# A change to a kernel

A Trainium2 kernel in raw Bass for eight cores. Each change is traced through the code before it is run; then its result is given, and at the end why.

## The inputs

From the reference program:

~~~python
D_MODEL = 1024
BATCH = 1
SEQ = 1024
DEPTH = 1
DEC_BATCH = 8
DEC_SEQ = 1
PAST_LEN = 2048
PAGE_SIZE = 128
SSM_EXPAND = 2
D_INNER = SSM_EXPAND * D_MODEL
SSM_HEAD_DIM = 64
SSM_HEADS = D_INNER // SSM_HEAD_DIM
SSM_GROUPS = 4
SSM_HPG = SSM_HEADS // SSM_GROUPS
D_STATE = 128
CONV_W = 4
CONV_DIM = D_INNER + 2 * SSM_GROUPS * D_STATE
SSD_CHUNK = 128
SB_HEAD_DIM = 64
SB_HEADS = D_MODEL // SB_HEAD_DIM
SB_KV_HEADS = 4
SB_REP = SB_HEADS // SB_KV_HEADS
SB_Q_BLOCK = 128
SB_SCALE = SB_HEAD_DIM ** -0.5
SB_BIAS_INIT = -7.0
D_FF = 4 * D_MODEL
DEEPNORM_ALPHA = (2.0 * DEPTH) ** 0.25
DEEPNORM_BETA = (8.0 * DEPTH) ** -0.25
LN_EPS = 1e-5
RMS_EPS = 1e-5
IN_SIZES = (D_INNER, CONV_DIM, SSM_HEADS, SB_HEADS * SB_HEAD_DIM,
            SB_KV_HEADS * SB_HEAD_DIM, SB_KV_HEADS * SB_HEAD_DIM, 2 * D_MODEL)
IN_DIM = sum(IN_SIZES)
IN_SPLITS = tuple(int(s) for s in np.cumsum(IN_SIZES)[:-1])
kernel_name = "hybrid_ssd_stickbreak_deepnorm_step"
~~~

The reference program's inputs, by name, type and shape, before any split over the cores:

~~~text
x_prompt: float32 [1, 1024, 1024]
x_sample: float32 [8, 1, 1024]
cache_k: float32 [1, 160, 128, 4, 64]
cache_v: float32 [1, 160, 128, 4, 64]
state_ssm: float32 [1, 8, 32, 64, 128]
state_conv: float32 [1, 8, 3, 3072]
page_table: int32 [8, 16]
w_in: float32 [1, 1024, 8736]
conv_w: float32 [1, 4, 3072]
conv_b: float32 [1, 3072]
dt_bias: float32 [1, 32]
a_log: float32 [1, 32]
d_skip: float32 [1, 32]
ssm_norm_w: float32 [1, 2048]
w_ssm_br: float32 [1, 2048, 1024]
w_attn_br: float32 [1, 1024, 1024]
sb_logit_bias: float32 [1, 16]
w_out: float32 [1, 1024, 1024]
ln1_g: float32 [1, 1024]
ln1_b: float32 [1, 1024]
w_up: float32 [1, 1024, 4096]
w_down: float32 [1, 4096, 1024]
ln2_g: float32 [1, 1024]
ln2_b: float32 [1, 1024]
~~~

## The kernel

This version passes the check below. Parts that the changes do not touch are left out, as marked.

~~~python
from contextlib import ExitStack
import numpy as np
import concourse.bass as bass
from concourse import mybir
F32 = mybir.dt.float32
F32R = mybir.dt.float32r
I32 = mybir.dt.int32
ACT = mybir.ActivationFunctionType
ALU = mybir.AluOpType
AX_X = mybir.AxisListType.X
NCORES = 8
D = 1024
SEQ = 1024
NDEC = 8
KT = D // 128
OWN = SEQ // NCORES
OWN0 = SEQ - OWN
NT = SEQ + 2
W = OWN + 1
NCH = SEQ // 128
HALF = NCH // 2
D_INNER = 2048
XT = D_INNER // 128
HEADS = 32
GROUPS = 4
CONV_DIM = D_INNER + 2 * GROUPS * 128
CT = CONV_DIM // 128
# ... lines 28 to 39 left out
NPIECE = NT // 3
PIECES = [(n * NPIECE, (n + 1) * NPIECE) for n in range(3)]
RAWLEN = 3 + SEQ + 4
ACCLEN = RAWLEN - 3
CW = 4 + W
RAWC = 3 + OWN + 4
ACCC = RAWC - 3
NTAIL = 7
U_DT = 0
U_B = U_DT + 1
U_Q = U_B + GROUPS
U_K = U_Q + KT
U_V = U_K + 2
U_C = U_V + 2
U_SLOT = U_C + GROUPS
U_GATE = U_SLOT + 2 * XT
# ... lines 56 to 58 left out
U_UP = U_OUT + KT
U_DOWN = U_UP + UPT
N_UNIT = U_DOWN + 4 * KT
SPLIT = ([U_DT] + [U_B + n for n in range(GROUPS)] + [U_K, U_K + 1, U_V, U_V + 1]
# ... lines 63 to 68 stand in the diff
OBANKS = 5
CENTRE = ((0, 1), (1, 2), (2, 4), (4, 6), (6, 8))
C_ID, C_TRI, C_KEEP, C_FAR, C_ONE, C_LIVE, C_ROW = 0, 128, 256, 384, 512, 640, 650
C_SEL, C_SELJ, C_LATER, C_FOLD, C_END = 651, 779, 795, 923, 939
def build(nc):
    def din(name, shape, dt=F32):
        return nc.dram_tensor(name, shape, dt, kind="ExternalInput").ap()
# ... lines 76 to 81 stand in the diff
    convp_in = din("convp", [128, CT, 8])
    headp_in = din("headp", [HEADS, 2])
    colp_in = din("colp", [128, 3 * 16 + 4 * KT])
    sbd_in = din("sbd", [128, 1])
    pages_in = din("pages", [128, PAGES], I32)
    cache_k = din("cache_k", [N_POOL * 128, 256])
    cache_v = din("cache_v", [N_POOL * 128, 256])
    h0_in = din("h0", [128, XT, 128])
    y_out = dout("y", [128, KT, W])
    kv_out = dout("kv", [128, 4, W])
    hl_out = dout("hl", [XT, 128, 128])
    tail_out = dout("tail", [128, CT, NTAIL])
    hd_out = dout("hd", [128, XT, 128])
    cum_scr = nc.dram_tensor("cum_scr", [HEADS, OWN], F32, kind="Internal").ap()
    with ExitStack() as ctx:
# ... lines 97 to 103 left out
        xh = sb("xh", [128, KT, NT], F32R)
        xl = sb("xl", [128, KT, NT], F32R)
        late = nc.alloc_sbuf_tensor_at("late", [128, 2 * KT * NT], F32, offset=x_at)
        xo = sb("xo", [128, KT, CW])
        ring = sb("ring", [128, RING, KT, 128])
# ... lines 109 to 130 left out
        raw = sb("raw", [128, RAWLEN + 1])
# ... lines 132 to 140 left out
        tail = sb("tail_sb", [128, CT, NTAIL])
        y1 = sb("y1", [128, 2, W])
        sqacc = sb("sqacc", [128, W])
        t2 = sb("t2", [128, W])
        small = sb("small", [128, 64])
        PS = ctx.enter_context(nc.psum_tensor("PS", [128, 8, 512], F32))
# ... lines 147 to 169 left out
        CE = cut(big, 1024, 2, 2, 128)
# ... lines 171 to 195 left out
        s_w = [sem(f"s_w{n}") for n in range(RING + MORE)]
        s_cst, s_convp, s_par = sem("s_cst"), sem("s_convp"), sem("s_par")
        s_own, s_xo = sem("s_own"), sem("s_xo")
        s_xh, s_xl, s_wh, s_wl = sem("s_xh"), sem("s_xl"), sem("s_wh"), sem("s_wl")
        s_ptab, s_pidx = sem("s_ptab"), sem("s_pidx")
        s_kpg, s_vpg = sem("s_kpg"), sem("s_vpg")
        s_cumw, s_out = sem("s_cumw"), sem("s_out")
        s_h0in, s_hdo = [sem(f"s_h0in{n}") for n in range(4)], [sem(f"s_hdo{n}") for n in range(4)]
        s_kh, s_kl, s_qh, s_ql = sem("s_kh"), sem("s_kl"), sem("s_qh"), sem("s_ql")
        s_cumr = [sem("s_cumr0"), sem("s_cumr1")]
        s_hlo = sem("s_hlo")
        s_unit = sem("s_unit")
        s_raw, s_conv, s_silu, s_tail = sem("s_raw"), sem("s_conv"), sem("s_silu"), sem("s_tail")
        s_rawc, s_convc, s_siluc = sem("s_rawc"), sem("s_convc"), sem("s_siluc")
        s_init = sem("s_init")
# ... lines 211 to 216 left out
        s_wdT, s_wdc, s_od, s_odc = sem("s_wdT"), sem("s_wdc"), sem("s_od"), sem("s_odc")
        s_vtr, s_vtok = sem("s_vtr"), sem("s_vtok")
        s_cb, s_cbm, s_diag, s_bc, s_bcc = sem("s_cb"), sem("s_cbm"), sem("s_diag"), sem("s_bc"), sem("s_bcc")
# ... lines 220 to 224 left out
        s_wtr, s_wtc, s_pv, s_pvc = sem("s_wtr"), sem("s_wtc"), sem("s_pv"), sem("s_pvc")
        s_xtr, s_xw, s_st, s_hl, s_hl1 = sem("s_xtr"), sem("s_xw"), sem("s_st"), sem("s_hl"), sem("s_hl1")
        s_y, s_y1, s_pd, s_ydm, s_yd, s_h = sem("s_y"), sem("s_y1"), sem("s_pd"), sem("s_ydm"), sem("s_yd"), sem("s_h")
# ... lines 228 to 235 left out
        place, loads, before = [], [], []
        for u in range(N_UNIT):
            n = (u - U_GATE) % len(s_w)
            further = u >= U_GATE and n >= RING
            at = n if further else (U_GATE + n if u >= U_GATE else u) % RING
# ... lines 241 to 244 left out
        def tile_at(u):
            return ring[:, place[u]] if place[u] < RING else more[place[u] - RING]
# ... lines 247 to 259 left out
        def _(sp):
            def load(u):
                old = before[u]
                if old in SPLIT and place[u] < RING:
                    sp.wait_ge(s_wl, SPLIT.index(old) + 1)
# ... lines 265 to 274 stand in the diff
            sp.dma_start(convp[:, :, :], convp_in).then_inc(s_convp, 16)
            load(2)
# ... lines 277 to 285 stand in the diff
                    sp.dma_start(kv_out[:, 2:4, :], vT[:, :, OWN0:OWN0 + W]).then_inc(s_out, 16)
            sp.wait_ge(s_tail, CT)
            sp.dma_start(tail_out, tail[:, :, :]).then_inc(s_out, 16)
            for lo in range(0, KT, 2):
                hi = lo + 2
                sp.wait_ge(*normed(1, hi - 2))
                sp.wait_ge(*normed(1, hi - 1))
                sp.dma_start(y_out[:, lo:hi, :], res[:, lo:hi, :]).then_inc(s_out, 16)
            sp.wait_ge(s_out, 16 * 7)
            for n in range(4):
                sp.wait_ge(s_hdo[n], 16 * (XT // 4))
            sp.wait_ge(s_hlo, 16 * XT)
        @block.tensor
        def _(pe):
            mm, tr = nc.tensor.matmul, nc.tensor.transpose
            def passes(out, place, k, hi, lo, start, stop):
                w_hi, w_lo = wh[:, place, k, :], wl[:, place, k, :]
# ... lines 303 to 319 stand in the diff
                        op.then_inc(s_unit, 1)
                    for f in between:
                        f(i)
# ... lines 323 to 325 left out
            def own_tokens(u, out, before=0):
                w = weights(u)
                for k in range(KT):
                    op = mm(out, w[:, k, :], xo[:, k, 4 - before:CW], start=(k == 0), stop=(k == KT - 1))
                op.then_inc(s_unit, 1)
            def turn_tokens(src, b0):
# ... lines 332 to 345 stand in the diff
            pe.wait_ge(s_raw, 1)
            all_tokens(U_B + 2, 3)
            turn_b(1)
            pe.wait_ge(s_raw, 2)
            all_tokens(U_B + 3, 0)
            turn_b(2)
            pe.wait_ge(s_raw, 3)
            pe.wait_ge(s_xo, 16)
# ... lines 354 to 359 left out
            def turn_dt():
# ... lines 361 to 364 left out
                tr(PS[:, 6, 256:288], dtr[:, OWN0:SEQ], ident[0:HEADS, 0:HEADS])
                tr(PS[:, 6, 288:320], dtu[:, 0:OWN], ident[0:HEADS, 0:HEADS])
                for n in range(2):
                    op = mm(PS[:, 6, 320 + 16 * n:336 + 16 * n], sel, dtl[:, 16 * n:16 * n + 16], start=True, stop=True)
                op.then_inc(s_dtT, 1)
            def key_scores(c):
                pe.wait_ge(s_kst, 4 * c + 4)
                for jb in range(4):
                    op = mm(PS[32 * jb:32 * jb + 32, 3, :], qbd[:, c, :], kst[:, jb, :], start=(c == 0), stop=(c == 1))
# ... lines 374 to 401 left out
            mm(PS[:, 7, 0:1], later, ld[:, 0:1], start=True, stop=True).then_inc(s_later, 1)
# ... lines 403 to 417 left out
            for n in range(GROUPS):
                if n == 3:
                    pe.wait_ge(s_rawc, 1)
                own_tokens(U_C + n, PS[:, n % 3, 0:CW], 4)
                if n == 0:
                    pe.wait_ge(s_odv, 1)
                    for c in range(2):
                        op = mm(PS[:, 7, 256 + 16 * c:272 + 16 * c], odv[:, 128 * c:128 * c + 128], fold, start=True, stop=True)
                    op.then_inc(s_odt, 1)
            pe.wait_ge(s_odc, 4)
            turn_tokens(vT[:, 0, :], 6).then_inc(s_vtr, 1)
            Y, PV, SIN, SOWN = (PS[:, 7, 128 * n:128 * n + 128] for n in range(4))
            def out_y(t):
                pe.wait_ge(s_M, t + 1)
                pe.wait_ge(s_CE, t + 1)
                pe.wait_ge(s_hl, t + 1)
                if t:
                    pe.wait_ge(s_y1, t)
                y = [PS[64 * h:64 * h + 64, 7, 0:128] for h in range(2)]
                for h in range(2):
                    mm(y[h], xdt[:, t % 2, 64 * h:64 * h + 64], M[:, t % 2, h, :], start=True, stop=False)
                for h in range(2):
                    op = mm(y[h], hst[:, t % 2, 64 * h:64 * h + 64], CE[:, t % 2, h, :], start=False, stop=True)
                op.then_inc(s_y, 1)
            def turn_weights(t):
                pe.wait_ge(s_we, t + 1)
                turn_tokens(zb, 5).then_inc(s_wtr, 1)
# ... lines 445 to 454 stand in the diff
                        op = mm(PS[64 * k:64 * k + 64, 7, 128:256], vtok[:, HALF * half + kb, 64 * kv:64 * kv + 64],
                                wts[:, 512 * k + 128 * kb:512 * k + 128 * kb + 128], start=(kb == 0), stop=(kb == HALF - 1))
                op.then_inc(s_pv, 1)
            def scores(t):
                n, half = t // 2, 1 - t % 2
                if t:
                    pe.wait_ge(s_ab, t)
                else:
                    pe.wait_ge(s_vtok, 2)
                pe.wait_ge(s_ql, n + 1)
                pe.wait_ge(s_kl, n // 4 + 1)
                keys = slice(512 * half, 512 * half + 512)
                for i, (a, b) in enumerate(((0, 0), (0, 1), (1, 0))):
                    for k in range(2):
                        rows = slice(64 * k, 64 * k + 64)
                        op = mm(PS[:, 3 + k, :], qsplit[rows, a, :], ksplit[rows, b, keys], start=(i == 0), stop=(i == 2))
                op.then_inc(s_sc, 1)
            def turn_x(t):
                pe.wait_ge(s_silu, GROUPS + t + 1)
                pe.wait_ge(s_wtc, t + 1)
                turn_tokens(xs, 5).then_inc(s_xtr, 1)
            def state(t):
# ... lines 477 to 482 stand in the diff
                op.then_inc(s_st, 1)
            def slot_zero_b0():
                turn_tokens(vT[:, 1, :], 3).then_inc(s_vtr, 1)
            def slot_zero_b1():
                pe.wait_ge(s_siluc, GROUPS)
                pe.wait_ge(s_vtok, 1)
                for g in range(GROUPS):
                    op = mm(PS[:, 7, 128 * g:128 * g + 128], bown[:, g, 0:OWN], cown[:, g, 0:OWN], start=True, stop=True)
# ... lines 491 to 493 left out
                for n in range(2 * GROUPS):
                    op = mm(PS[:, 5 + n // 4, 128 * (n % 4):128 * (n % 4) + 128], ones, diag[:, n, :], start=True, stop=True)
                op.then_inc(s_bc, 1)
            for t in range(XT):
                u = U_SLOT + 2 * t
                if t == 0:
                    pe.wait_ge(s_kv, 4)
                elif t == 1:
                    pe.wait_ge(s_bcc, 1)
                else:
# ... lines 504 to 523 stand in the diff
                else:
                    pe.wait_ge(s_rawc, GROUPS)
                all_tokens(u + 1, 0, [between])
                if t:
                    state(t - 1)
            def out_units(o, us, src, ready=None):
                if o >= OBANKS:
                    pe.wait_ge(*evacuated(o - OBANKS))
                for n, u in enumerate(us):
                    w = weights(u)
                    for k in range(KT):
# ... lines 535 to 537 left out
                        op = mm(PS[:, o % OBANKS, 0:W], w[:, k, :], src[:, i, :], start=(i == 0),
                                stop=(i == KT * len(us) - 1))
                    op.then_inc(s_unit, 1)
            last = XT - 1
            for n in range(2 * KT):
                if n == 0:
                    pe.wait_ge(s_raw, GROUPS + XT)
                if n == 3:
# ... lines 546 to 556 stand in the diff
                if n == 9:
                    out_y(last)
            pe.wait_ge(s_pvc, XT)
            for n in range(KT):
                out_units(O_ATT + n, [U_ATT + n], aT)
                if n == 3:
                    pe.wait_ge(s_h, 4 * XT)
                    mm(PS[:, 6, 0:W], ones, sqacc[:, :], start=True, stop=True).then_inc(s_rms, 1)
            for n in range(KT):
                out_units(O_SSM + n, [U_SSM + 2 * n, U_SSM + 2 * n + 1], hT)
            def mean(l, o):
                pe.wait_ge(s_acc, 5 * l + 5)
                mm(PS[:, 6, 0:W], ones, racc, start=True, stop=False)
                for n in (KT - 2, KT - 1):
                    pe.wait_ge(*evacuated(o + n))
                    op = mm(PS[:, 6, 0:W], ones, res[:, n, :], start=False, stop=(n == KT - 1))
                op.then_inc(s_mean, 1)
            def variance(l):
                for c, (lo, hi) in enumerate(CENTRE):
                    pe.wait_ge(s_sqs, len(CENTRE) * l + c + 1)
                    for n in range(lo, hi):
                        op = mm(PS[:, 7, 0:W], ones, sqs[:, n, :], start=(n == 0), stop=(n == KT - 1))
# ... lines 579 to 594 left out
        def _(act):
            def fn(out, in_, f, **kw):
                return nc.scalar.activation(out, in_, f, **kw)
            def split_w(u):
                i = SPLIT.index(u)
                act.wait_ge(*loaded(u))
                if i >= SETS:
                    act.wait_ge(s_unit, SPLIT[i - SETS] + 1)
                nc.scalar.copy(wh[:, i % SETS], tile_at(u)).then_inc(s_wh, 1)
            def split_x(k):
                act.wait_ge(s_x[k], 16)
                nc.scalar.copy(xh[:, k, :], xin[k]).then_inc(s_xh, 1)
            def keep_raw(i, ct, b0):
                if i:
                    act.wait_ge(s_conv, 4 * i)
                    act.wait_ge(s_tail, i if i <= GROUPS else i + GROUPS)
                nc.scalar.copy(raw[:, 3:3 + 2 * NPIECE].rearrange("p (a b) -> p a b", a=2), PS[:, b0:b0 + 2, 0:NPIECE])
                nc.scalar.copy(raw[:, 3 + 2 * NPIECE:3 + SEQ], PS[:, b0 + 2, 0:SEQ - 2 * NPIECE])
                nc.scalar.copy(raw[:, 3 + SEQ:6 + SEQ], convp[:, ct, 5:8])
                nc.scalar.copy(raw[:, RAWLEN - 1:RAWLEN], PS[:, b0 + 2, SEQ - 2 * NPIECE:SEQ + 1 - 2 * NPIECE]).then_inc(s_raw, 1)
            def conv_silu(i, own):
                act.wait_ge(s_conv, 4 * i + 4)
                fn(own[:, 0:OWN], xs[:, OWN0:SEQ], ACT.Silu)
                fn(own[:, OWN:OWN + 1], xs[:, ACCLEN - 1:ACCLEN], ACT.Silu).then_inc(s_own, 1)
                act.wait_ge(s_own, i + 1)
                fn(xs[:, :], xs[:, :], ACT.Silu).then_inc(s_silu, 1)
            def keep_all(n, dst, b0):
                act.wait_ge(s_unit, U_K + n + 1)
                nc.scalar.copy(dst.rearrange("p (a b) -> p a b", a=3), PS[:, b0:b0 + 3, 0:NPIECE]).then_inc(s_kv, 1)
            act.wait_ge(s_w[0], 16)
# ... lines 625 to 633 stand in the diff
            split_w(U_B + 1)
            act.wait_ge(s_unit, U_B + 1)
            keep_raw(0, 16, 3)
            split_w(U_B + 2)
# ... lines 638 to 642 left out
            act.wait_ge(s_unit, U_B + 2)
            keep_raw(1, 17, 0)
            split_w(U_B + 3)
# ... lines 646 to 652 left out
            act.wait_ge(s_unit, U_B + 3)
            keep_raw(2, 18, 3)
            act.wait_ge(s_dt, 11)
            fn(dte[:, 0:OWN0], dtv[:, 1:OWN0 + 1], ACT.Exp).then_inc(s_dta, 1)
            fn(dte[:, OWN0:SEQ], dtu[:, 0:OWN], ACT.Exp, bias=dtu[:, OWN - 1:OWN], scale=-1.0).then_inc(s_dta, 1)
            fn(dtl[:, SEQ:SEQ + 1], dtl[:, SEQ:SEQ + 1], ACT.Exp).then_inc(s_dta, 1)
            conv_silu(2, bown[:, 2, :])
            act.wait_ge(s_unit, U_B + 4)
            keep_raw(3, 19, 0)
            def keep_q(n):
                act.wait_ge(s_unit, U_Q + n + 1)
                nc.scalar.copy(qT[:, n, :], PS[:, 3 + n % 3, 0:W]).then_inc(s_qev, 1)
# ... lines 665 to 672 left out
            act.wait_ge(s_cumw, 16)
# ... lines 674 to 690 left out
            for n in range(GROUPS):
                act.wait_ge(s_unit, U_C + n + 1)
                nc.scalar.copy(rawc[:, n, 0:3 + OWN], PS[:, n % 3, 1:4 + OWN])
                nc.scalar.copy(rawc[:, n, 3 + OWN:6 + OWN], convp[:, 20 + n, 5:8])
                nc.scalar.copy(rawc[:, n, RAWC - 1:RAWC], PS[:, n % 3, 4 + OWN:5 + OWN]).then_inc(s_rawc, 1)
# ... lines 696 to 703 left out
            def attention_softplus(t):
                n = t // 2
                act.wait_ge(s_sc, t + 1)
                if t == 0:
                    act.wait_ge(s_tail, 2 * GROUPS)
                    act.wait_ge(s_odc, 4)
# ... lines 710 to 723 left out
            def keep_weights(t):
# ... lines 725 to 727 left out
                nc.scalar.copy(wts, PS[:, 5:7, :].rearrange("p a b -> p (a b)")).then_inc(s_wtc, 1)
            def split_keys(c):
# ... lines 730 to 732 left out
                else:
                    act.wait_ge(s_sc, XT // 2)
                nc.scalar.copy(ksplit[:, 0, :], kT[:, c, 0:SEQ]).then_inc(s_kh, 1)
            def split_queries(n):
# ... lines 737 to 742 left out
                nc.scalar.copy(qsplit[:, 0, :], qT[:, n, 0:OWN]).then_inc(s_qh, 1)
            def store_state(t):
                act.wait_ge(s_pd, 4 * t + 4)
                act.dma_start(hd_out[:, t, :], h0[:, t % 4, :]).then_inc(s_hdo[t % 4], 16)
            def load_state(t):
# ... lines 748 to 762 stand in the diff
                fn(CE[:, t % 2], CE[:, t % 2], ACT.Exp).then_inc(s_ceexp, 1)
            def slot_silu(t):
                if t >= 2:
                    act.wait_ge(s_y1, t - 1)
                    act.wait_ge(s_yd, t - 1)
                conv_silu(GROUPS + t, xown[:, t % 2, :])
            split_keys(0)
            for t in range(XT):
                u = U_SLOT + 2 * t
                if t:
                    act.wait_ge(s_unit, u)
                    keep_raw(GROUPS + t - 1, t - 1, 0)
                act.wait_ge(s_unit, u + 1)
# ... lines 776 to 778 left out
                nc.scalar.copy(hT[:, t, :], PS[:, 5, 0:W]).then_inc(s_zg, 1)
                if t == 0:
                    split_queries(0)
                if t:
                    attention_exp(t - 1)
# ... lines 784 to 790 stand in the diff
                if t:
                    keep_weights(t - 1)
                    act.preload_act_table_set("silu_and_others")
# ... lines 794 to 798 left out
                if t % 2 and t + 1 < XT:
                    split_queries((t + 1) // 2)
                if t == XT // 2 - 1:
                    split_keys(1)
            last = XT - 1
            store_state(last - 1)
            act.wait_ge(s_unit, U_GATE)
            keep_raw(GROUPS + last, last, 0)
            attention_exp(last)
            decay_exp(last)
            def gate(n):
                act.wait_ge(s_unit, U_GATE + n + 1)
# ... lines 811 to 813 left out
            keep_weights(last)
            slot_silu(last)
# ... lines 816 to 820 left out
            def norm_tail(l):
                for c, (lo, hi) in enumerate(CENTRE):
                    act.wait_ge(s_ctr, len(CENTRE) * l + c + 1)
                    fn(sqs[:, lo:hi, :], res[:, lo:hi, :], ACT.Square).then_inc(s_sqs, 1)
# ... lines 825 to 831 left out
            for n in range(UPT):
                act.wait_ge(s_unit, U_UP + n + 1)
# ... lines 834 to 836 left out
        def _(dve):
            v = nc.vector
            tt, ts, stt, copy = v.tensor_tensor, v.tensor_scalar, v.scalar_tensor_tensor, v.tensor_copy
            def split_w(u):
                i = SPLIT.index(u)
                dve.wait_ge(s_wh, i + 1)
                tt(wl[:, i % SETS], tile_at(u), wh[:, i % SETS].bitcast(F32), ALU.subtract).then_inc(s_wl, 1)
            def split_x(k):
                dve.wait_ge(s_xh, k + 1)
                tt(xl[:, k, :], xin[k], xh[:, k, :].bitcast(F32), ALU.subtract).then_inc(s_xl, 1)
            v.memset(wh[:, 0, :, HEADS:128].bitcast(F32), 0.0).then_inc(s_init, 1)
            v.memset(wl[:, 0, :, HEADS:128].bitcast(F32), 0.0).then_inc(s_init, 1)
            v.memset(small[:, 0:1], EPS).then_inc(s_init, 1)
            v.memset(raw[:, 0:3], 0.0).then_inc(s_init, 1)
            v.memset(sqacc[:, :], 0.0).then_inc(s_init, 1)
            v.memset(qbd[:, :, :], 0.0).then_inc(s_init, 1)
            def conv(i, ct):
                dve.wait_ge(s_raw, i + 1)
                if 0 < i <= GROUPS:
# ... lines 856 to 861 stand in the diff
                    stt(xs[:, :], raw[:, k:k + ACCLEN], convp[:, ct, k:k + 1], xs[:, :], ALU.mult, ALU.add).then_inc(s_conv, 1)
            def keep_b(j):
                dve.wait_ge(s_btr, j + 1)
                copy(btok[:, :, 128 * j:128 * j + 128],
                     PS[:, 6:8, :].rearrange("p a (c n) -> p (a c) n", n=128)).then_inc(s_btok, 1)
# ... lines 867 to 875 stand in the diff
            dve.wait_ge(s_unit, U_DT + 1)
            ts(dtr.rearrange("p (a b) -> p a b", a=3), PS[0:HEADS, 0:3, 0:NPIECE], headp[:, 0:1], None, ALU.add).then_inc(s_dt, 1)
            split_w(U_B + 1)
# ... lines 879 to 882 left out
            split_w(U_B + 2)
# ... lines 884 to 890 left out
            split_w(U_B + 3)
# ... lines 892 to 899 left out
            v.memset(dtv[:, OWN0:OWN0 + 1], 0.0).then_inc(s_dt, 1)
            dve.wait_ge(s_dt, 9)
            one_b = cst[0:HEADS, C_ONE:C_ONE + 1]
            dve.wait_ge(s_cst, 16)
# ... lines 904 to 910 left out
            tt(dte[:, 0:SEQ], dte[:, 0:SEQ], dtr[:, 0:SEQ], ALU.mult).then_inc(s_dt, 1)
            ts(dtl[:, 0:16], selj, dtr[:, SEQ:SEQ + 1], None, ALU.mult).then_inc(s_dt, 1)
            ts(dtl[:, 16:32], selj, dtl[:, SEQ:SEQ + 1], None, ALU.mult).then_inc(s_dt, 1)
# ... lines 914 to 919 left out
            tt(tokw[:, :, :], PS[:, 6, 0:320].rearrange("p (c h) -> p c h", h=HEADS),
               live.rearrange("p (c o) -> p c o", o=1).to_broadcast([128, 10, HEADS]), ALU.mult).then_inc(s_tokw, 1)
            copy(dec[:, :, :].rearrange("p a b -> p (a b)"), PS[:, 6, 320:352]).then_inc(s_dec, 1)
            dve.wait_ge(s_qev, KT)
            for c in range(2):
                for k in range(2):
                    copy(qbd[64 * k:64 * k + 64, c, 8 * c + 4 * k:8 * c + 4 * k + 4],
                         qT[64 * k:64 * k + 64, 4 * c:4 * c + 4, OWN]).then_inc(s_qbd, 1)
            for i in range(8):
# ... lines 929 to 931 left out
                copy(kst[:, i % 4, :], PS[:, 6 + i % 2, :]).then_inc(s_kst, 1)
# ... lines 933 to 939 left out
            copy(small[:, 48:49], PS[:, 7, 0:1]).then_inc(s_dd, 1)
# ... lines 941 to 944 left out
            copy(wdT.rearrange("p x j h -> p (x j h)"), PS[:, 6, :]).then_inc(s_wdc, 1)
            dve.wait_ge(s_od, 1)
            copy(odv, PS[:, 7, 0:256]).then_inc(s_odv, 1)
            dve.wait_ge(s_odt, 1)
            for c in range(2):
                for k in range(2):
                    at = 256 + 16 * c + 8 * c + 4 * k
                    copy(aT[64 * k:64 * k + 64, 4 * c:4 * c + 4, OWN], PS[64 * k:64 * k + 64, 7, at:at + 4]).then_inc(s_odc, 1)
# ... lines 953 to 961 left out
            def split_keys(c):
                dve.wait_ge(s_kh, c + 1)
                tt(ksplit[:, 1, :], kT[:, c, 0:SEQ], ksplit[:, 0, :].bitcast(F32), ALU.subtract).then_inc(s_kl, 1)
            def split_queries(n):
                dve.wait_ge(s_qh, n + 1)
                tt(qsplit[:, 1, :], qT[:, n, 0:OWN], qsplit[:, 0, :].bitcast(F32), ALU.subtract).then_inc(s_ql, 1)
            for n, b0 in enumerate((6, 3)):
# ... lines 969 to 972 left out
                copy(vtok[:, :, 128 * n:128 * n + 128],
                     PS[:, b0:b0 + 2, :].rearrange("p a (c d) -> p (a c) d", d=128)).then_inc(s_vtok, 1)
            dve.wait_ge(s_cb, 1)
            tt(cbm, PS[:, 7, :].rearrange("p (g l) -> p g l", g=GROUPS),
               tri.rearrange("p (o l) -> p o l", o=1).to_broadcast([128, GROUPS, 128]), ALU.mult).then_inc(s_cbm, 1)
            dve.wait_ge(s_bc, 1)
            copy(bcd, PS[:, 5:7, :]).then_inc(s_bcc, 1)
            def out_y(t):
                dve.wait_ge(s_y, t + 1)
                if t >= 2:
                    dve.wait_ge(s_h, 4 * (t - 2) + 1)
                stt(y1[:, t % 2, 0:OWN], xown[:, t % 2, 0:OWN], dskip[:, t:t + 1], PS[:, 7, 0:128], ALU.mult,
                    ALU.add).then_inc(s_y1, 1)
# ... lines 986 to 991 stand in the diff
                else:
                    copy(aT[:, n, 0:OWN], PS[:, 7, 128:256]).then_inc(s_pvc, 1)
            def weigh_x(t):
# ... lines 995 to 997 left out
                if t >= 2:
                    dve.wait_ge(s_y, t - 1)
                tt(xw.rearrange("p (c h d) -> p c h d", h=2, d=64), PS[:, 5:7, :].rearrange("p a (c h d) -> p (a c) h d", h=2, d=64),
                   tokw[:, 0:NCH, 2 * t:2 * t + 2].rearrange("p c (h o) -> p c h o", o=1).to_broadcast([128, NCH, 2, 64]),
                   ALU.mult).then_inc(s_xw, 1)
                tt(xdt[:, t % 2, :].rearrange("p (h d) -> p h d", d=64), PS[:, 6, 384:512].rearrange("p (h d) -> p h d", d=64),
                   tokw[:, 8, 2 * t:2 * t + 2].rearrange("p (h o) -> p h o", o=1).to_broadcast([128, 2, 64]),
                   ALU.mult).then_inc(s_xw, 1)
            def attention_sums(t):
                upper = t % 2 == 0
                heads = lb.rearrange("p (k s) -> p k s", k=2)
                own = heads[:, :, 512 - OWN:512]
                of_own = lambda m: m.rearrange("p (o s) -> p o s", o=1).to_broadcast([128, 2, OWN])
# ... lines 1011 to 1023 left out
                if upper:
                    copy(carry, heads[:, :, 0]).then_inc(s_carry, 1)
# ... lines 1026 to 1028 left out
            def decays(t):
                dve.wait_ge(s_cumr[t % 2], 16 * (t // 2 + 1))
                if t >= 2:
                    dve.wait_ge(s_y, t - 1)
# ... lines 1033 to 1035 left out
            def decays_cb(t):
                dve.wait_ge(s_ceexp, t + 1)
                dve.wait_ge(s_cbm, 1)
                g = t // (XT // GROUPS)
                tt(M[:, t % 2], M[:, t % 2], cbm[:, g:g + 1, :].to_broadcast([128, 2, 128]), ALU.mult).then_inc(s_M, 1)
            def keep_state(t):
                dve.wait_ge(s_st, t + 1)
                if t >= 2:
                    dve.wait_ge(s_y, t - 1)
                if t:
                    dve.wait_ge(s_hlo, 16 * t)
                copy(hst[:, t % 2, :], PS[:, 7, 256:384])
                dve.wait_ge(s_cend, t + 1)
                tt(hlast[:, :].rearrange("p (h d) -> p h d", d=64), PS[:, 7, 256:384].rearrange("p (h d) -> p h d", d=64),
                   cend[:, 2 * t:2 * t + 2].rearrange("p (h o) -> p h o", o=1).to_broadcast([128, 2, 64]),
                   ALU.mult).then_inc(s_hl1, 1)
                dve.wait_ge(s_hl1, t + 1)
                tt(hlast[:, :], hlast[:, :], PS[:, 7, 384:512], ALU.add).then_inc(s_hl, 1)
            def decode_y(t):
# ... lines 1055 to 1060 left out
                stt(y1[:, t % 2, OWN:OWN + 1], xown[:, t % 2, OWN:OWN + 1], dskip[:, t:t + 1], yd, ALU.mult,
                    ALU.add).then_inc(s_yd, 1)
            for t in range(XT):
                u = U_SLOT + 2 * t
# ... lines 1065 to 1078 stand in the diff
                if t:
                    keep_state(t - 1)
                if t % 2 and t + 1 < XT:
                    split_queries((t + 1) // 2)
                if t == XT // 2 - 1:
                    split_keys(1)
# ... lines 1085 to 1093 stand in the diff
            out_y(last)
            def bank(o, n_units):
                dve.wait_ge(s_unit, n_units)
                return PS[:, o % OBANKS, 0:W]
            dve.wait_ge(s_gev, 2 * KT)
            dve.wait_ge(s_st, XT)
# ... lines 1100 to 1104 left out
            tt(gT[:, 0:KT, :], gT[:, 0:KT, :], nrm[:, 1:2, :].to_broadcast([128, KT, W]), ALU.mult).then_inc(s_gs, 1)
# ... lines 1106 to 1110 left out
            for n in range(KT):
                stt(res[:, n, :], xo[:, n, 4:CW], ALPHA, bank(O_OUT + n, U_OUT + n + 1), ALU.mult, ALU.add).then_inc(s_bev, 1)
            def norm(l):
# ... lines 1114 to 1116 left out
                for lo, hi in CENTRE:
                    tt(res[:, lo:hi, :], res[:, lo:hi, :], nrm[:, 0:1, :].to_broadcast([128, hi - lo, W]),
# ... lines 1119 to 1137 left out
        def _(pool):
            g_ = nc.gpsimd
            tt, ts, copy = g_.tensor_tensor, g_.tensor_scalar, g_.tensor_copy
            pool.dma_start(ptab[:, :], pages_in).then_inc(s_ptab, 16)
            pool.wait_ge(s_ptab, 16)
            pool.wait_ge(s_cst, 16)
            ts(pidx[:, :], ptab[:, :], 128.0, cst[:, C_ROW:C_ROW + 1], ALU.mult, ALU.add).then_inc(s_pidx, 1)
            pool.wait_ge(s_pidx, 1)
            def load_pages(cache, s):
                for n in range(PAGES):
# ... lines 1148 to 1159 stand in the diff
            load_pages(cache_v, s_vpg)
            for n in range(GROUPS):
                pool.wait_ge(s_rawc, n + 1)
                copy(tail[:, 20 + n, :], rawc[:, n, OWN:OWN + NTAIL]).then_inc(s_tail, 1)
            for n in range(2 * GROUPS):
                if n < GROUPS:
                    pool.wait_ge(s_silu, n + 1)
                    col = bown[:, n, OWN:OWN + 1]
# ... lines 1168 to 1171 left out
            def decay_c(t):
                g = t // (XT // GROUPS)
                pool.wait_ge(s_ceexp, t + 1)
                copy(cend[:, 2 * t:2 * t + 2], CE[:, t % 2, :, OWN - 1]).then_inc(s_cend, 1)
                pool.wait_ge(s_cend, t + 1)
                tt(CE[:, t % 2], CE[:, t % 2], cown[:, g:g + 1, 0:OWN].to_broadcast([128, 2, 128]), ALU.mult).then_inc(s_CE, 1)
            def decode_state(t):
                g = t // (XT // GROUPS)
                xd = small[:, 8 + t:9 + t]
                xcol = xown[:, t % 2, OWN:OWN + 1]
                pool.wait_ge(s_silu, GROUPS + t + 1)
                if t == 0:
                    pool.wait_ge(s_bcc, 1)
                    pool.wait_ge(s_dec, 1)
                pool.wait_ge(s_h0in[t % 4], 16 * (t // 4 + 1))
                tt(xd, xcol, dec[:, 0, t:t + 1], ALU.mult).then_inc(s_pd, 1)
                ts(h0[:, t % 4, :], h0[:, t % 4, :], dec[:, 1, t:t + 1], None, ALU.mult).then_inc(s_pd, 1)
                pool.wait_ge(s_pd, 4 * t + 2)
                if t:
                    pool.wait_ge(s_yd, t)
                ts(t2[:, 0:128], bcd[:, 0, 128 * g:128 * g + 128], xd, None, ALU.mult).then_inc(s_pd, 1)
                pool.wait_ge(s_pd, 4 * t + 3)
                tt(h0[:, t % 4, :], h0[:, t % 4, :], t2[:, 0:128], ALU.add).then_inc(s_pd, 1)
                pool.wait_ge(s_pd, 4 * t + 4)
# ... lines 1196 to 1202 stand in the diff
                tt(t2[:, :], hT[:, t, :], hT[:, t, :], ALU.mult).then_inc(s_h, 1)
                pool.wait_ge(s_h, 4 * t + 2)
                tt(sqacc[:, :], sqacc[:, :], t2[:, :], ALU.add).then_inc(s_h, 1)
                ts(hT[:, t, :], hT[:, t, :], nrmw[:, t:t + 1], None, ALU.mult).then_inc(s_h, 1)
            for t in range(XT + 1):
# ... lines 1208 to 1217 stand in the diff
            gate(XT - 1)
            for n in range(KT):
                pool.wait_ge(s_bev, KT + n + 1)
# ... lines 1221 to 1234 left out
def _tile(w):
    return w.reshape(KT, 128, 128).transpose(1, 0, 2).reshape(128, KT * 128)
def _columns(v):
    return v.reshape(-1, 128).T
# ... lines 1239 to 1280 left out
def kernel(x_prompt, x_sample, cache_k, cache_v, state_ssm, state_conv, page_table,
# ... lines 1282 to 1287 left out
    shared = {
        "wdt": w_in0[:, COL_DT:COL_DT + HEADS].reshape(KT, 128, HEADS).transpose(1, 0, 2),
        "w": _weight_tiles(w_in0, f(w_ssm_br)[0], f(w_attn_br)[0], f(w_out)[0], f(w_up)[0], f(w_down)[0]),
        "headp": np.stack([f(dt_bias)[0], f(a_log)[0]], axis=1),
        "colp": np.concatenate([np.repeat(f(d_skip)[0].reshape(16, 2), 64, axis=1).T,
# ... lines 1293 to 1296 left out
        "cache_k": f(cache_k)[0].reshape(N_POOL * 128, 256),
        "cache_v": f(cache_v)[0].reshape(N_POOL * 128, 256),
# ... lines 1299 to 1302 left out
    for c in range(NCORES):
        n = OWN * (c + 1)
        x = np.zeros((NT, D), np.float32)
        x[SEQ - n:SEQ] = f(x_prompt)[0, :n]
# ... lines 1307 to 1312 stand in the diff
            "h0": f(state_ssm)[0, c].reshape(XT, 128, 128).transpose(1, 0, 2),
        }
        in_maps.append({**shared, **{k: np.ascontiguousarray(a) for k, a in own.items()}})
# ... lines 1316 to 1318 left out
    rows = lambda a: a.transpose(2, 1, 0).reshape(a.shape[2], -1)
# ... lines 1320 to 1322 left out
    tail = [rows(r[c]["tail"]) for c in range(NCORES)]
    prompt = lambda a: np.concatenate([b[:OWN] for b in a])
    sample = lambda a: np.stack([b[OWN:OWN + 1] for b in a])
    kv = (4, HD)
    return (
        prompt(y)[None],
        sample(y),
        prompt(k).reshape(1, 1, SEQ, *kv),
        prompt(v).reshape(1, 1, SEQ, *kv),
        np.ascontiguousarray(r[-1]["hl"].transpose(0, 2, 1)).reshape(1, 1, HEADS, 64, 128),
        tail[-1][None, None, 0:3],
        sample(k).reshape(1, NDEC, 1, *kv),
        sample(v).reshape(1, NDEC, 1, *kv),
        np.stack([r[c]["hd"].transpose(1, 0, 2).reshape(HEADS, 64, 128) for c in range(NCORES)])[None],
        np.stack([t[4:7] for t in tail])[None],
    )
~~~

## The check

Each version is built for the chip and then run in the instruction-level simulator with its race detector on. The run must end, and the outputs must be finite and agree with the reference within bounds. A version can fail by a data race, a semaphore race, a deadlock, NaN or inf, wrong values, a read of memory that it has not written, or a refusal by the build. The simulator fills memory that was never written with NaN and refuses most reads of bytes that still belong to an earlier tile.

## Change 1, to the kernel above

~~~diff
--- before.py
+++ after.py
@@ -63,6 +63,8 @@
          + [U_SLOT + 2 * t + 1 for t in range(XT)])
 RING = 5
 SETS = 2
+LAG = 2
+WARM = 28
 MORE = (2 * KT * NT - (UPT + 2 * KT) * W) // (KT * 128)
 O_GATE, O_ATT, O_SSM, O_OUT, O_UP = 0, 2 * KT, 3 * KT, 4 * KT, 5 * KT
 O_DOWN = O_UP + UPT
@@ -76,6 +78,7 @@
     def dout(name, shape):
         return nc.dram_tensor(name, shape, F32, kind="ExternalOutput").ap()
     x_in = din("x", [128, KT, NT])
+    xo_in = din("xown_in", [128, KT, CW])
     w_in = din("w", [N_UNIT - 1, 128, KT * 128])
     wdt_in = din("wdt", [128, KT, HEADS])
     cst_in = din("cst", [128, C_END])
@@ -265,10 +268,20 @@
                 elif old is not None:
                     sp.wait_ge(s_unit, old + 1)
                 sp.dma_start(tile_at(u).rearrange("p k n -> p (k n)"), w_in[u - 1]).then_inc(s_w[place[u]], 16)
+            def load_cum(t):
+                if t >= 2:
+                    sp.wait_ge(s_y, t - 1)
+                else:
+                    sp.wait_ge(s_odc, 4)
+                    sp.wait_ge(s_cumw, 16)
+                sp.dma_start(CE[:, t % 2].rearrange("p h l -> p (h l)"),
+                              cum_scr[2 * t:2 * t + 2].rearrange("h l -> (h l)").rearrange("(o n) -> o n", o=1)
+                              .to_broadcast([128, 2 * OWN])).then_inc(s_cumr[t % 2], 16)
             sp.dma_start(wdt, wdt_in).then_inc(s_w[0], 16)
             for k in range(KT):
+                if k == LAG:
+                    load(1)
                 sp.dma_start(xin[k], x_in[:, k, :]).then_inc(s_x[k], 16)
-            load(1)
             sp.dma_start(headp[:, :], headp_in).then_inc(s_par, 16)
             sp.dma_start(colp[:, :], colp_in).then_inc(s_par, 16)
             sp.dma_start(sbd[:, :], sbd_in).then_inc(s_par, 16)
@@ -277,9 +290,12 @@
             sp.dma_start(cst[:, :], cst_in).then_inc(s_cst, 16)
             for u in range(3, RING):
                 load(u)
-            sp.dma_start(xo[:, :, :], x_in[:, :, OWN0 - 4:OWN0 + W]).then_inc(s_xo, 16)
+            sp.dma_start(xo[:, :, :], xo_in).then_inc(s_xo, 16)
             for u in range(RING, N_UNIT):
                 load(u)
+                t, odd = divmod(u - U_SLOT - RING - 1, 2)
+                if not odd and 0 <= t < XT:
+                    load_cum(t)
                 if u == U_SLOT + 2:
                     sp.wait_ge(s_kv, 4)
                     sp.dma_start(kv_out[:, 0:2, :], kT[:, :, OWN0:OWN0 + W]).then_inc(s_out, 16)
@@ -303,17 +319,12 @@
                 mm(out, w_hi, hi, start=start, stop=False)
                 mm(out, w_hi, lo, start=False, stop=False)
                 return mm(out, w_lo, hi, start=False, stop=stop)
-            def all_tokens(u, b0, between=(), k_outer=False):
+            def all_tokens(u, b0, between=()):
                 i_split = SPLIT.index(u)
                 pe.wait_ge(s_wl, i_split + 1)
-                if k_outer:
-                    order = [(k, n) for k in range(KT) for n in range(3)]
-                else:
-                    order = [(k, n) for n in range(3) for k in range(KT)]
+                order = [(k, n) for n in range(3) for k in range(KT)]
                 for i, (k, n) in enumerate(order):
                     lo, hi = PIECES[n]
-                    if k_outer:
-                        pe.wait_ge(s_xl, k + 1)
                     op = passes(PS[:, b0 + n, 0:NPIECE], i_split % SETS, k, xh[:, k, lo:hi], xl[:, k, lo:hi], k == 0,
                                 k == KT - 1)
                     if i == len(order) - 1:
@@ -332,14 +343,31 @@
                 for c in range(NCH):
                     op = tr(PS[:, b0 + c // 4, 128 * (c % 4):128 * (c % 4) + 128], src[:, 128 * c:128 * c + 128], ident)
                 return op
-            all_tokens(U_DT, 0, k_outer=True)
-            pe.wait_ge(s_cst, 16)
+            def step_of_unit(u, b0, k):
+                for n, (lo, hi) in enumerate(PIECES):
+                    op = passes(PS[:, b0 + n, 0:NPIECE], SPLIT.index(u), k, xh[:, k, lo:hi], xl[:, k, lo:hi], k == 0,
+                                k == KT - 1)
+                if k == KT - 1:
+                    op.then_inc(s_unit, 1)
+            pe.wait_ge(s_init, 5)
+            for _ in range(WARM):
+                mm(PS[:, 7, 0:128], sqacc[:, 0:128], sqacc[:, 0:128], start=True, stop=True)
+            pe.wait_ge(s_wl, 1)
+            for k in range(KT + LAG):
+                if k < KT:
+                    pe.wait_ge(s_xl, k + 1)
+                    step_of_unit(U_DT, 0, k)
+                if k == LAG:
+                    pe.wait_ge(s_wl, 2)
+                if k >= LAG:
+                    step_of_unit(U_B, 3, k - LAG)
             def turn_b(j):
+                if j == 0:
+                    pe.wait_ge(s_cst, 16)
                 pe.wait_ge(s_silu, j + 1)
                 if j:
                     pe.wait_ge(s_btok, j)
                 turn_tokens(xs, 6).then_inc(s_btr, 1)
-            all_tokens(U_B, 3)
             pe.wait_ge(s_dt, 1)
             all_tokens(U_B + 1, 0)
             turn_b(0)
@@ -445,10 +473,12 @@
             def attend(t):
                 n, half = t // 2, 1 - t % 2
                 pe.wait_ge(s_wtc, t + 1)
-                if t:
-                    pe.wait_ge(s_y1, t)
+                if t == 0:
+                    pe.wait_ge(s_cbm, 1)
                 else:
-                    pe.wait_ge(s_cbm, 1)
+                    pe.wait_ge(s_hl, t)
+                if t >= 2:
+                    pe.wait_ge(s_y1, t - 1)
                 for kb in range(HALF):
                     for k in range(2):
                         kv = 2 * (n // 4) + k
@@ -477,6 +507,8 @@
                 g = t // (XT // GROUPS)
                 pe.wait_ge(s_xw, 2 * t + 2)
                 pe.wait_ge(s_pvc, t + 1)
+                if t:
+                    pe.wait_ge(s_y1, t)
                 for c in range(NCH):
                     op = mm(SIN if c < NCH - 1 else SOWN, btok[:, c, 128 * g:128 * g + 128], xw[:, 128 * c:128 * c + 128],
                             start=(c in (0, NCH - 1)), stop=(c >= NCH - 2))
@@ -504,20 +536,21 @@
                     pe.wait_ge(s_xw, 2 * t - 2)
                 own_tokens(u, PS[:, 5, 0:W])
                 def between(i):
-                    if i == 5 and t >= 2:
-                        out_y(t - 2)
                     if i == KT - 1 and t == 0:
                         slot_zero_b0()
                     if i == (KT - 1 if t > 1 else KT + 4) and t:
                         pe.wait_ge(s_zg, t + 1)
                         turn_weights(t - 1)
-                    if i == (KT + 3 if t else KT + 5):
+                    if i == KT + 5 and t == 0:
                         scores(t)
                     if i == 2 * KT - 1:
                         if t == 0:
                             slot_zero_b1()
                         else:
+                            scores(t)
                             attend(t - 1)
+                            if t >= 2:
+                                out_y(t - 2)
                             turn_x(t - 1)
                 if t:
                     pe.wait_ge(s_raw, GROUPS + t)
@@ -546,11 +579,11 @@
                     pe.wait_ge(s_ab, XT)
                 out_units(O_GATE + n, [U_GATE + n], xo[:, :, 4:CW])
                 if n == 1:
-                    out_y(last - 1)
                     pe.wait_ge(s_xw, 2 * last)
                     turn_weights(last)
                 if n == 3:
                     attend(last)
+                    out_y(last - 1)
                     turn_x(last)
                 if n == 6:
                     state(last)
@@ -625,9 +658,9 @@
             act.wait_ge(s_init, 1)
             nc.scalar.copy(wh[:, 0, :, 0:HEADS], wdt).then_inc(s_wh, 1)
             for k in range(KT):
+                if k == LAG:
+                    split_w(U_B)
                 split_x(k)
-                if k == KT - 1:
-                    split_w(U_B)
             act.wait_ge(s_par, 48)
             fn(headp[:, 1:2], headp[:, 1:2], ACT.Exp).then_inc(s_dta, 1)
             act.wait_ge(s_convp, 16)
@@ -748,15 +781,6 @@
                 if t >= 4:
                     act.wait_ge(s_hdo[t % 4], 16 * (t // 4))
                 act.dma_start(h0[:, t % 4, :], h0_in[:, t, :]).then_inc(s_h0in[t % 4], 16)
-            def load_cum(t):
-                if t >= 2:
-                    act.wait_ge(s_y, t - 1)
-                else:
-                    act.wait_ge(s_odc, 4)
-                    act.wait_ge(s_cumw, 16)
-                act.dma_start(CE[:, t % 2].rearrange("p h l -> p (h l)"),
-                              cum_scr[2 * t:2 * t + 2].rearrange("h l -> (h l)").rearrange("(o n) -> o n", o=1)
-                              .to_broadcast([128, 2 * OWN])).then_inc(s_cumr[t % 2], 16)
             def decay_exp(t):
                 act.wait_ge(s_seg, 2 * t + 2)
                 fn(M[:, t % 2], M[:, t % 2], ACT.Exp)
@@ -784,7 +808,6 @@
                     decay_exp(t - 1)
                 if t + 1 < XT:
                     split_w(u + 3)
-                load_cum(t)
                 if t >= 2:
                     store_state(t - 2)
                 load_state(t)
@@ -856,6 +879,8 @@
                     dve.wait_ge(s_btr, i)
                 elif i:
                     dve.wait_ge(s_xtr, i - GROUPS)
+                if i < GROUPS:
+                    copy(tail[:, ct, :], raw[:, SEQ:SEQ + NTAIL]).then_inc(s_tail, 1)
                 ts(xs[:, :], raw[:, 0:ACCLEN], convp[:, ct, 0:1], convp[:, ct, 4:5], ALU.mult, ALU.add).then_inc(s_conv, 1)
                 for k in range(1, 4):
                     dve.wait_ge(s_conv, 4 * i + k)
@@ -867,9 +892,9 @@
             dve.wait_ge(s_wh, 1)
             tt(wl[:, 0, :, 0:HEADS], wdt, wh[:, 0, :, 0:HEADS].bitcast(F32), ALU.subtract).then_inc(s_wl, 1)
             for k in range(KT):
+                if k == LAG:
+                    split_w(U_B)
                 split_x(k)
-                if k == KT - 1:
-                    split_w(U_B)
             dve.wait_ge(s_init, 6)
             dve.wait_ge(s_par, 48)
             dve.wait_ge(s_dta, 1)
@@ -986,6 +1011,8 @@
             def keep_output(t):
                 n = t // 2
                 dve.wait_ge(s_pv, t + 1)
+                if t:
+                    dve.wait_ge(s_y, t)
                 if t % 2:
                     dve.wait_ge(s_pvc, t)
                     tt(aT[:, n, 0:OWN], aT[:, n, 0:OWN], PS[:, 7, 128:256], ALU.add).then_inc(s_pvc, 1)
@@ -1065,14 +1092,14 @@
                 if t:
                     decays(t - 1)
                     conv(GROUPS + t - 1, t - 1)
-                if t >= 2:
-                    out_y(t - 2)
                 if t:
                     decays_cb(t - 1)
                 if t + 1 < XT:
                     split_w(u + 3)
                 if t:
                     keep_output(t - 1)
+                    if t >= 2:
+                        out_y(t - 2)
                     weigh_x(t - 1)
                     decode_y(t - 1)
                 attention_sums(t)
@@ -1085,9 +1112,9 @@
             last = XT - 1
             decays(last)
             conv(GROUPS + last, last)
-            out_y(last - 1)
             decays_cb(last)
             keep_output(last)
+            out_y(last - 1)
             weigh_x(last)
             decode_y(last)
             keep_state(last)
@@ -1148,12 +1175,11 @@
                     pool.indirect_dma_start(out=page[:, n, :], out_offset=None, in_=cache,
                                             in_offset=bass.IndirectOffsetOnAxis(ap=pidx[:, n:n + 1], axis=0)).then_inc(s, 16)
             pool.wait_ge(s_xl, KT)
+            pool.wait_ge(s_xo, 16)
             load_pages(cache_k, s_kpg)
             def keep_tail(i, ct):
                 pool.wait_ge(s_raw, i + 1)
                 copy(tail[:, ct, :], raw[:, SEQ:SEQ + NTAIL]).then_inc(s_tail, 1)
-            for j in range(GROUPS):
-                keep_tail(j, 16 + j)
             pool.wait_ge(s_dt, 11)
             pool.dma_start(cum_scr, dtu[:, 0:OWN]).then_inc(s_cumw, 16)
             pool.wait_ge(s_ktr, 8)
@@ -1196,7 +1222,7 @@
                 tt(t2[:, 0:128], h0[:, t % 4, :], bcd[:, 1, 128 * g:128 * g + 128], ALU.mult).then_inc(s_ydm, 1)
             def gate(t):
                 pool.wait_ge(s_y1, t + 1)
-                pool.wait_ge(s_yd, t + 1)
+                pool.wait_ge(s_yd, min(t + 2, XT))
                 pool.wait_ge(s_zs, t + 1)
                 tt(hT[:, t, :], hT[:, t, :], y1[:, t % 2, :], ALU.mult).then_inc(s_h, 1)
                 pool.wait_ge(s_h, 4 * t + 1)
@@ -1208,10 +1234,10 @@
                 if t:
                     keep_tail(GROUPS + t - 1, t - 1)
                     decay_c(t - 1)
+                if t:
+                    decode_state(t - 1)
                 if t >= 2:
                     gate(t - 2)
-                if t:
-                    decode_state(t - 1)
                 if t:
                     pool.wait_ge(s_hl, t)
                     pool.dma_start(hl_out[t - 1], hlast[:, :]).then_inc(s_hlo, 16)
@@ -1307,6 +1333,7 @@
         x[SEQ] = f(x_sample)[c, 0]
         own = {
             "x": x.T.reshape(KT, 128, NT).transpose(1, 0, 2),
+            "xown_in": x[OWN0 - 4:OWN0 + W].T.reshape(KT, 128, CW).transpose(1, 0, 2),
             "cst": _constants(c),
             "convp": np.concatenate([conv, f(state_conv)[0, c]], axis=0).reshape(8, CT, 128).transpose(2, 1, 0),
             "pages": np.broadcast_to(f(page_table)[c], (128, PAGES)),
~~~

### Trace

1. Hunks, in order.
- Constants LAG=2, WARM=28; input `xown_in` [128, KT, CW], whose host slice comes at the end.
- SP: `load_cum` (CE halves, s_cumr, s_y, s_odc, s_cumw) moves here from ACT. `load(1)` goes between x pieces 1 and 2. `xo` loads from `xo_in`.
- PE start: `k_outer` goes; 28 warm matmuls go to bank 7 from `sqacc`; U_DT (banks 0-2) and U_B (banks 3-5) interleave; the s_cst wait moves to `turn_b(0)`.
- PE slots: `attend` and `state` get new waits; `scores(t)`, `attend(t-1)`, `out_y(t-2)`, `turn_x(t-1)` run in that order at i=23; the tail at n=3 matches.
- ACT and DVE: `split_w(U_B)` before `split_x(2)`.
- DVE: tail copy inside `conv` for i<4; `keep_output` waits on s_y; `out_y` after it.
- Pool: a wait on s_xo, four `keep_tail` calls gone, `decode_state` before `gate`, s_yd wait raised.

2. `xown_in`. CW = 4+129 = 133. `x[OWN0 - 4:OWN0 + W]` with OWN0=896 is rows 892..1024 inclusive, 133 rows out of NT=1026, laid out like "x". The values equal the old slice. DRAM name and shape are consistent.

3. Start on three queues. ACT issues wdt, x0, x1, U_B, x2..x7, and DVE the same. Does U_B wait for a free set? `i >= SETS` is 1 >= 2, false, so only s_w[1] is needed, and SP issues `load(1)` after x1 without a wait. DVE's `s_wh >= 2` is the second s_wh increment; its s_wl becomes 2. PE: k=0 waits s_xl 1, k=1 waits s_xl 2, k=2 waits s_xl 3 and s_wl 2 and then does U_B's step 0; k=7 finishes U_DT (s_unit=1); k=9 does U_B step 7 (s_unit=2). Sets 0 and 1 match SPLIT indices 0 and 1. `split_w(U_B+1)` overwrites set 0 only after s_unit >= 1. DVE reads banks 0-2 after s_unit 1 while PE writes 3-5: different banks. Each piece has a bank of its own, so interleaving groups does not clear another's bits.

4. Warm matmuls. Who writes `sqacc` first? `v.memset(sqacc[:, :], 0.0)` is the fifth s_init increment, all from DVE in order, and PE waits for 5. That also covers the wh/wl padding memsets. Operands are fp32 [128,128] of a 129-wide buffer, into 128 columns of bank 7; nobody reads that result, and bank 7's next writer is PE itself. Pool's first write to sqacc follows s_y1, long after PE has moved on. The ident used by `turn_b(0)` is guarded by its own s_cst wait, and no transpose comes earlier.

5. s_tail has two incrementers now. Could a Pool increment satisfy a wait meant for DVE's? DVE gives increments 1..4 in `conv(0..3)`. Pool's next ones follow `s_rawc`, which ACT raises after `keep_raw(3)` in its program, so the waits for 1, 2 and 3 see DVE alone. The wait for 4 sits in `keep_raw(4)` in slot 1; it also requires s_conv 16, which DVE raises behind its four copies. ACT's softplus at t=0 waits 8, needing all of both engines. From then on Pool alone increments, and SP's CT=24 is 4+4+16. The copy reads raw[1024..1030], inside RAWLEN=1031, after s_raw, and `keep_raw(i+1)` waits for s_tail i+1. Closed.

6. `load_cum` on SP. u = U_SLOT+6+2t. For t=0, the preceding load(U_SLOT+5) replaces U_SLOT, not in SPLIT, so SP has seen s_unit >= U_SLOT+1, and PE reached that unit past its own `s_odc` 4. The aliases of `big` are left out, but this start, like ACT's, follows that unit. For t=7, s_y >= 6 means out_y(5) is done, the last reader of CE[1]; PE there had waited s_CE 6 (Pool), s_M 6 and s_hl 6 (through s_cend). For t=15, u = U_GATE+4 exists and s_y >= 14 comes from out_y(13) in slot 15. Does SP block weights needed for that? Before load_cum(t) it has loaded through slot t+3's first unit, and out_y(t-2) runs in slot t. No cycle.

7. Waits lost on ACT with the removed block. `load_state(0)` now has no s_odc wait before its DMA. But ACT has waited `s_unit, u + 1` in slot 0, and PE issued that unit after s_odc 4, so the order survives. The s_cumw wait also exists earlier on ACT. M and CE exps follow s_seg, from `decays`, which waits s_cumr and s_y.

8. Bank 7, all four quarters, PE writes against DVE reads.
Slot 1: attend(0) after s_cbm; keep_output(0) has no s_y wait, and no out_y follows; state(0) waits s_pvc 1. Clean.
Slot 2: attend(1) waits s_hl 1 (keep_state(0)'s reads done); out_y(0) waits s_M 1, s_CE 1, s_hl 1; keep_output(1) waits s_pv 2 and s_y 1, so DVE starts reading only when both PE writes have landed. DVE out_y(0) follows. state(1) waits s_pvc 2 and s_y1 1. Clean.
Slot 8: attend(7) waits s_hl 7 and s_y1 6; out_y(6); keep_output(7) needs s_y 7; state(7) waits s_y1 7. Clean.
End: attend(15), out_y(14), keep_output(15) with s_y 15, state(15) with s_y1 15, out_y(15) with s_hl 16. No read overlaps a write.
Groups are finished before the next start flag in the bank, so cleared bits lose nothing.

9. Deadlock over the new waits, slot t. PE's scores(t) needs s_ab t; attend(t-1) needs s_hl t-1 (DVE's previous iteration) and s_wtc t; out_y(t-2) needs results of iteration t-1. Then DVE's keep_output is free, weigh_x needs turn_x, state(t-1) follows. DVE's attention_sums(t) needs scores(t), issued already. At t=1 scores now follows turn_weights(0), which needs only s_we 1 from the previous sums and exp. All edges go backwards.

10. Pool. Iteration t: decode_state(t-1) then gate(t-2). gate overwrites t2, which DVE's decode_y(t-1) reads; `min(t + 2, XT)` for argument t-2 gives s_yd >= t, that very decode. decode_y(t-1) depends on s_ydm t, raised before the gate, and on DVE after out_y(t-2); out_y(t-2) waits gate(t-4). No cycle. Iteration 16: gate(14) waits 16; gate(15) waits min(17,16)=16, reachable. decode_y(t-1) writes the y1 column last read by gate(t-3), earlier on Pool than s_ydm t. In decode_state(t), the ts that rewrites t2 sits behind gate(t-2)'s add and behind `pool.wait_ge(s_pd, 4 * t + 2)`, which counts Pool instructions issued after that add.

11. Weighing. No fault was met. The riskiest new access is PE's out_y write to bank 7 between attend and DVE's PV read; `dve.wait_ge(s_y, t)` in `keep_output` closes it, with `pe.wait_ge(s_y1, t)` in `state`. The remaining doubt lies in left-out lines (the body of decode_y, the aliases of `big`). The forecast is a pass.

Verdict before the run: it passes the check (chance of passing: 87 in 100).

### Result

The version passed the check. It also gave the right result on a Trainium2 chip.

## Why change 1 passed

A near version failed with a data race:

~~~text
PsumBankConflict: PSUM bank conflict (core 0): DVE READ(PS) and the earlier PE WRITE(PS) both use PSUM bank 7, partitions 0-31, and nothing orders them: the earlier instruction is PE instruction #1192 and engine DVE is only synchronized with PE instructions through #1189.
Prior Instruction I-1758 :  PE Matmult out=[dt.float32@PS_set+3584:[[4096, 64], [1, 128]]] in=[dt.float32@big_set+1024:[[4608, 128], [1, 128]], dt.float32@hst_set:[[256, 128], [1, 64]]] start_tensor_calc=False stop_tensor_calc=True tile_size=(128, 64) tile_position=(0, 0) 
[cut]
~~~

From that version to this one:

~~~diff
--- before.py
+++ after.py
@@ -476,4 +476,8 @@
                 if t == 0:
                     pe.wait_ge(s_cbm, 1)
+                else:
+                    pe.wait_ge(s_hl, t)
+                if t >= 2:
+                    pe.wait_ge(s_y1, t - 1)
                 for kb in range(HALF):
                     for k in range(2):
@@ -504,4 +508,6 @@
                 pe.wait_ge(s_xw, 2 * t + 2)
                 pe.wait_ge(s_pvc, t + 1)
+                if t:
+                    pe.wait_ge(s_y1, t)
                 for c in range(NCH):
                     op = mm(SIN if c < NCH - 1 else SOWN, btok[:, c, 128 * g:128 * g + 128], xw[:, 128 * c:128 * c + 128],
@@ -574,9 +580,9 @@
                 out_units(O_GATE + n, [U_GATE + n], xo[:, :, 4:CW])
                 if n == 1:
-                    out_y(last - 1)
                     pe.wait_ge(s_xw, 2 * last)
                     turn_weights(last)
                 if n == 3:
                     attend(last)
+                    out_y(last - 1)
                     turn_x(last)
                 if n == 6:
@@ -1006,4 +1012,6 @@
                 n = t // 2
                 dve.wait_ge(s_pv, t + 1)
+                if t:
+                    dve.wait_ge(s_y, t)
                 if t % 2:
                     dve.wait_ge(s_pvc, t)
@@ -1105,7 +1113,7 @@
             decays(last)
             conv(GROUPS + last, last)
-            out_y(last - 1)
             decays_cb(last)
             keep_output(last)
+            out_y(last - 1)
             weigh_x(last)
             decode_y(last)
@@ -1215,5 +1223,5 @@
             def gate(t):
                 pool.wait_ge(s_y1, t + 1)
-                pool.wait_ge(s_yd, t + 1)
+                pool.wait_ge(s_yd, min(t + 2, XT))
                 pool.wait_ge(s_zs, t + 1)
                 tt(hT[:, t, :], hT[:, t, :], y1[:, t % 2, :], ALU.mult).then_inc(s_h, 1)
@@ -1227,8 +1235,8 @@
                     keep_tail(GROUPS + t - 1, t - 1)
                     decay_c(t - 1)
+                if t:
+                    decode_state(t - 1)
                 if t >= 2:
                     gate(t - 2)
-                if t:
-                    decode_state(t - 1)
                 if t:
                     pool.wait_ge(s_hl, t)
~~~

The easiest place to break is PSUM bank 7. It holds `Y, PV, SIN, SOWN` as 128-column quarters, written by PE and read by DVE. The change issues `out_y(t - 2)` directly after `attend(t - 1)`, so PE can still be writing Y when `s_pv` lets DVE read PV. `keep_output` now waits `dve.wait_ge(s_y, t)`; `out_y(t - 2)`, in the renamed index, is the increment it waits for.

The near version lacked that line. Its message names a PE write at PS+3584 (7 × 512, bank 7), `start_tensor_calc=False stop_tensor_calc=True`, with `hst`: the third of `out_y`'s four matmuls, h=0. DVE was synchronized only through #1189. #1192 is three later, which fits `attend`'s last matmul as #1189. The DVE read is likely `keep_output`'s; the message does not name it.

The rule is in the message and the PSUM page: two engines on one bank and quadrant must be ordered, even at different columns.

In the kernel before the change, `attend` waited `s_y1, t`, so the Y write and its read were finished before PV was written. The replacements are `s_hl, t` and `s_y1, t - 1` in `attend`, `s_y1, t` in `state`, and the reordered `out_y` calls; their separate removal is not run.

The trace in hindsight. The forecast was right, by the real cause: step 8 walks bank 7 and step 11 names `dve.wait_ge(s_y, t)`.

Step 8 is false where it says "Groups are finished before the next start flag in the bank". In `out_y` the h=1 matmul starts while h=0 is open, and `attend` does likewise for k=1. They are safe because they lie on partitions 0-63 and 64-127, separate quadrants.

Step 1 is false at "i=23": `2 * KT - 1` is 15 with KT=8, so the four calls run at i=15 of the 24 steps; the order it gives is right.

Step 9 is loose at "needs only s_we 1": the call site also waits `s_zg, t + 1`, 2 at t=1; the order still holds.

The pass settles, for the simulator, the doubts over the left-out `decode_y` body and the aliases of `big`; steps 6, 7 and 10 leaned on left-out lines. The chip's right result is a separate observation.

To carry over. When a reorder puts a PE write between a matmul group and the DVE read of that group in one PSUM bank and quadrant, check that the reader waits for the last PE write issued there, or that this write waits for the read, and that the next PE write there waits for DVE's reads.
